# A change to a kernel

A Trainium2 kernel in raw Bass. Each change is traced through the code before it is run; then its result is given, and at the end why.

## The inputs

From the reference program:

~~~python
D_MODEL = 1024
BATCH = 1
SEQ = 512
DEPTH = 1
GDN_HEADS = 8
GDN_HEAD_DIM = 128
GDN_WIDTH = GDN_HEADS * GDN_HEAD_DIM
SSD_HEADS = 16
SSD_HEAD_DIM = 64
SSD_WIDTH = SSD_HEADS * SSD_HEAD_DIM
SSD_GROUPS = 2
SSD_STATE = 128
BC_WIDTH = SSD_GROUPS * SSD_STATE
MIX_WIDTH = GDN_WIDTH + SSD_WIDTH
CONV_K = 7
CHUNK = 64
N_EXPERTS = 16
EXPERT_FF = 512
EC_FACTOR = 2
EPS = 1e-6
DT_MIN = 1e-3
DT_MAX = 0.1
CONV_CH = 3 * GDN_WIDTH + SSD_WIDTH + 2 * BC_WIDTH
GATE_CH = GDN_WIDTH + SSD_WIDTH
SCALAR_CH = 4 * GDN_HEADS + 2 * SSD_HEADS
PROJ_OUT = CONV_CH + GATE_CH + SCALAR_CH
F32 = jnp.float32
DEPTH_2 = 2
HEAD_DIM = 64
MLA_HEADS = 6
MLA_NOPE = 64
MLA_ROPE = 32
MLA_V = 64
MLA_Q_LORA = 256
MLA_KV_LORA = 128
NSA_HEADS = 6
NSA_KV_HEADS = 2
NSA_GROUP = NSA_HEADS // NSA_KV_HEADS
NSA_BRANCHES = 3
CMP_LEN = 32
CMP_STRIDE = 16
CMP_HIDDEN = 128
SEL_LEN = 64
SEL_TOPK = 16
WINDOW = 512
SB_HEADS = 4
D_MIX = MLA_HEADS * MLA_V + NSA_HEADS * HEAD_DIM + SB_HEADS * HEAD_DIM
def setup_inputs(seed=0):
    out = dict(first_inputs(seed))
    for name, value in second_inputs(seed + 1).items():
        if name != "x":
            out[name + "_2"] = value
    return out
def setup_inputs(seed=0):
    import zlib
    import numpy as np
    out = dict(_drawn_inputs(seed))
    spreads = {}
    factors = {'conv_b': 3.464,
     'gdn_norm_w': 4.628,
     'ssd_D': 6.873,
     'ssd_norm_w': 3.528,
     'norm2_w': 3.378,
     'ffn1_norm_2': 4.707,
     'mix_norm_2': 4.656,
     'mla_q_norm_2': 8.0,
     'mla_kv_norm_2': 8.0,
     'nsa_gate_bias_2': 5.224,
     'nsa_cmp_pos_k_2': 8.0,
     'ffn2_norm_2': 5.405,
     'final_norm_2': 8.184,
     'nsa_cmp_pos_v_2': 4.308}
    for name, (base, spread) in spreads.items():
        noise = np.random.default_rng([zlib.crc32(name.encode()), seed]).standard_normal(out[name].shape)
        drawn = base * np.exp(spread * noise) if base else spread * noise
        out[name] = __import__('jax').numpy.asarray(drawn.astype(out[name].dtype))
    for name, factor in factors.items():
        out[name] = (out[name] * factor).astype(out[name].dtype)
    return out
~~~

## The kernel

This version passes the check below. Parts that the changes do not touch are left out, as marked.

~~~python
from contextlib import ExitStack, contextmanager
import concourse.bass as bass
import numpy as np
from concourse import mybir
F32 = mybir.dt.float32
F32R = mybir.dt.float32r
U8 = mybir.dt.uint8
ALU = mybir.AluOpType
ACT = mybir.ActivationFunctionType
AX = mybir.AxisListType.X
P = 128
T = 512
D = 1024
KD = D // P
NT = T // P
SLAB = 2048
SLOTS = 4
# ... lines 18 to 23 left out
NE = 16
EF = 512
CAP = 64
FF = 2816
FT = FF // P
# ... lines 29 to 46 left out
        self.eng, self.sem, self.n = eng, sem, 0
# ... lines 48 to 51 left out
def cut(buf, at, *shape):
    n = int(np.prod(shape))
    flat = buf[:, at:at + n]
    if len(shape) == 1:
        return flat
    names = "abcd"[:len(shape)]
    return flat.rearrange(f"p ({' '.join(names)}) -> p {' '.join(names)}", **dict(zip(names, shape)))
def tok(t):
    return slice(t * P, (t + 1) * P)
def slab_landed(pe, landed, i):
    pe.wait_ge(landed[i % SLOTS], 16 * (i // SLOTS + 1))
def product(pe, out, weights, moving, n=KD):
    for k in range(n):
        ins = pe.matmul(out, weights(k), moving(k), start=(k == 0), stop=(k == n - 1))
    return ins
def columns(m, i, half, width=P):
# ... lines 68 to 75 left out
        def _(act):
            for k in range(tiles):
                if k >= 2:
                    act.wait_ge(summed, k - 1)
                act.activation(sq[:, k % 2, :], src[:, k, :], ACT.Square).then_inc(squared, 1)
            act.wait_ge(mean, 1)
            act.activation(rstd, rstd, ACT.Sqrt).then_inc(rooted, 1)
        @block.tensor
        def _(pe):
            for k in range(tiles):
                pe.wait_ge(squared, k + 1)
                pe.matmul(m.ps[:, 0, :], m.ones, sq[:, k % 2, :], start=(k == 0),
                          stop=(k == tiles - 1)).then_inc(summed, 1)
# ... lines 89 to 98 left out
def ffn_stage(nc, m, name, gain, slabs, scale):
    with ExitStack() as ctx:
# ... lines 101 to 109 left out
        with stage(nc, m, name) as (block, sem):
            landed = sem(2)
            hi_done, split, gated, used, silued, multiplied, hid_hi_done, hidden = sem(8)
# ... lines 113 to 135 left out
            def _(act):
# ... lines 137 to 153 left out
                def up(n, q=None):
# ... lines 155 to 164 left out
                def down(j, q=None):
                    w_part(ups + j + 2, j if q is None else q)
                ups_then_downs(act, up, down, lambda j: down(j, 0), downs - 2)
            @block.vector
            def _(dve):
# ... lines 170 to 184 left out
                def up(n, q=None):
# ... lines 186 to 194 left out
                def down(j, q=None):
                    w_part(ups + j + 2, j if q is None else q)
# ... lines 197 to 202 left out
            def _(pool):
                pool.wait_ge(chain, 1)
                for k in range(KD):
                    if k >= 2:
                        pool.wait_ge(x_done, k - 1)
                    pool.tensor_tensor(tmp[:, k % 2, :], m.resid[:, k, :], rstd, ALU.mult).then_inc(scaled, 1)
            @block.tensor
            def _(pe):
                def parts(out, w, q, x, start, stop):
                    pairs = ((w_hi, x[0]), (w_hi, x[1]), (w_lo, x[0]))
# ... lines 213 to 219 left out
                def up(n, q=None):
# ... lines 221 to 224 left out
                    for part, done in ((0, gated), (1, used)):
                        for k in range(KD):
                            if isinstance(n, int) and n == 0 and part == 0:
                                pe.wait_ge(x_done, k + 1)
                            at = k * 2 * P + part * P
# ... lines 230 to 232 left out
                def down(j, q=None, final=False):
# ... lines 234 to 253 left out
def down_stage(nc, m, name, slabs, first, src, tiles, scale):
    n_slabs = tiles // 2
    with ExitStack() as ctx:
# ... lines 257 to 260 left out
        with stage(nc, m, name) as (block, sem):
            landed = sem(SLOTS)
            hi_done, split, used, banked = sem(4)
            @block.sync
            def _(sp):
                for i in range(n_slabs):
                    if i >= SLOTS:
                        sp.wait_ge(split, 2 * (i - SLOTS + 1))
                    sp.dma_start(m.ring[:, i % SLOTS, :], slabs[first + i]).then_inc(landed[i % SLOTS], 16)
# ... lines 270 to 293 left out
            def _(pe):
                for i in range(n_slabs):
                    q, final = i % 2, i == n_slabs - 1
                    pe.wait_ge(split, 2 * i + 2)
                    for o in range(KD):
                        for r in range(2):
                            at = slice(r * D + o * P, r * D + (o + 1) * P)
# ... lines 301 to 307 left out
def constants():
# ... lines 309 to 316 left out
    def rope(rot, starts, width):
        half = rot // 2
        turn = np.zeros((P, P), np.float32)
# ... lines 320 to 355 left out
        def _(sp):
            sp.dma_start(w, io["w_scal"]).then_inc(loaded, 16)
            sp.dma_start(bias, io["scal_bias"].partition_broadcast(P)).then_inc(loaded, 16)
            sp.dma_start(a_log, io["scal_a_log"].partition_broadcast(P)).then_inc(loaded, 16)
# ... lines 360 to 424 left out
def mixer_tiles(nc, m, name, slabs, group, columns_in, n_conv, n_gate, c, gate, copies):
    tiles = n_conv + n_gate
    with stage(nc, m, name) as (block, sem):
        landed = sem(SLOTS)
        projected, steps, cols_in, gate_read, silued = sem(5)
        @block.sync
        def _(sp):
            sp.dma_start(m.cols, columns_in).then_inc(cols_in, 16)
            for i in range(tiles // 2):
                if i >= SLOTS:
                    sp.wait_ge(projected, 2 * (i - SLOTS + 1))
                sp.dma_start(m.ring[:, i % SLOTS, :], slabs[group * (tiles // 2) + i])\
                    .then_inc(landed[i % SLOTS], 16)
        @block.gpsimd
        def _(pool):
            for dst, src in copies:
                pool.tensor_copy(dst, src)
# ... lines 442 to 451 left out
        def _(dve):
            dve.wait_ge(cols_in, 16)
            done = 0
            for a in range(0, n_conv, 2):
                two = (a, a + 1)
                done = convolve(dve, m, [m.ps[:, n, :] for n in two], [c[:, n, :] for n in two],
# ... lines 458 to 460 left out
        def _(act):
            for n in range(n_conv):
                act.wait_ge(steps, 14 * (n // 2 + 1))
                act.activation(c[:, n, :], c[:, n, :], ACT.Silu)
            for n in range(n_gate):
                act.wait_ge(projected, n_conv + n + 1)
                act.activation(gate[:, n, :], m.ps[:, (n_conv + n) % 8, :], ACT.Silu)
def gdn_pair(nc, m, io, hp):
    w = m.work
    c = cut(w, 0, 6, T)
    gate = cut(w, 6 * T, 2, T)
    at = [8 * T]
# ... lines 473 to 482 left out
    upto, after = (m.upto_f, m.upto_b), (m.after_f, m.after_b)
# ... lines 484 to 490 left out
        def _(act):
            for n in range(4):
                act.activation(sq[:, n, :, :], c[:, n, :].rearrange("p (t i) -> p t i", t=NT), ACT.Square)\
                    .then_inc(squared, 1)
            for n in range(4):
                act.wait_ge(shifted, n + 1)
                act.activation(sq[:, n, :, :], sq[:, n, :, :], ACT.Sqrt).then_inc(rooted, 1)
        @block.tensor
        def _(pe):
            for n in range(4):
                pe.wait_ge(squared, n + 1)
                pe.matmul(m.ps[:, n, :], m.ones, sq[:, n, :, :].rearrange("p t i -> p (t i)"), start=True,
                          stop=True).then_inc(summed, 1)
# ... lines 504 to 518 left out
    with stage(nc, m, "gdn_tokens") as (block, sem):
        turned, laid, rowed, chain, freed, decays, decayed = sem(7)
        @block.gpsimd
        def _(pool):
            for i, (d, hh) in enumerate(chains):
                pool.tensor_tensor(x[:, i, :, :], m.ident.unsqueeze(1).to_broadcast([P, NT, P]),
                                   wide(cur["beta"][:, :, d, hh]), ALU.mult).then_inc(laid, 1)
            for i, (d, hh) in enumerate(chains):
                pool.tensor_tensor(gu[:, i, :, :], upto[d].unsqueeze(1).to_broadcast([P, NT, P]),
                                   wide(cur["g"][:, :, d, hh]), ALU.mult).then_inc(laid, 1)
        @block.tensor
        def _(pe):
            for n in range(4):
                for t in range(NT):
                    ins = pe.transpose(m.ps[:, n, tok(t)], c[:, 2 + n, tok(t)], m.ident)
                ins.then_inc(turned, 1)
# ... lines 535 to 545 left out
        def _(dve):
            by_chunk = lambda bank: m.ps[:, bank, :].rearrange("p (t i) -> p t i", t=NT)
            for i, (d, hh) in enumerate(chains):
                dve.wait_ge(turned, hh + 1)
# ... lines 550 to 553 left out
                dve.wait_ge(turned, 2 + hh + 1)
# ... lines 555 to 568 left out
        def _(act):
            for i in range(4):
                for half, dst in ((0, q_dec), (1, dec)):
                    act.wait_ge(decays, 2 * i + half + 1)
                    act.activation(dst[:, i, :, :].rearrange("p t i -> p (t i)"), m.ps[:, 2 * i + half, :],
                                   ACT.Exp).then_inc(decayed, 1)
# ... lines 575 to 577 left out
        def _(pe):
            for i, (d, hh) in enumerate(chains):
                for bank, rhs in ((i, lambda t: kb[:, i, t, :]), (4 + i, lambda t: c[:, hh, tok(t)])):
                    for t in range(NT):
                        ins = pe.matmul(m.ps[:, bank, tok(t)], c[:, 2 + hh, tok(t)], rhs(t), start=True,
                                        stop=True)
                    ins.then_inc(scored, 1)
# ... lines 585 to 595 left out
        def _(pool):
            for piece in (x, xt):
                for i in range(4):
                    pool.tensor_copy(piece[:, i, :, :], m.ident.unsqueeze(1).to_broadcast([P, NT, P]))
    with stage(nc, m, "gdn_inverse") as (block, sem):
        first, copied, filled, updated = sem(4)
        levels = 7
        @block.tensor
        def _(pe):
            for l in range(levels):
                for i in range(4):
# ... lines 607 to 611 left out
                    ins.then_inc(first, 1)
# ... lines 613 to 623 left out
        def _(act):
            for l in range(levels):
                for i in range(4):
                    act.wait_ge(first, 4 * l + i + 1)
                    act.activation(xp[:, i, :, :].rearrange("p t i -> p (t i)"), m.ps[:, 2 * i, :], ACT.Copy)\
                        .then_inc(copied, 1)
# ... lines 630 to 642 left out
    with stage(nc, m, "gdn_recurrence") as (block, sem):
# ... lines 644 to 685 left out
        def _(act):
# ... lines 687 to 690 left out
            for s in range(NT):
# ... lines 692 to 698 left out
                for d in range(2):
                    t = s if d == 0 else NT - 1 - s
                    act.activation(o[:, 2 * d:2 * d + 2, t, :],
                                   m.ps[:, ob[e], 2 * d * P:(2 * d + 2) * P].rearrange("p (h i) -> p h i", h=2),
                                   ACT.Copy).then_inc(o_read, 1)
# ... lines 704 to 720 left out
    with stage(nc, m, "gdn_out") as (block, sem):
        added, squared, summed, shifted, rooted, chain = sem(6)
        both = [o[:, hh, :, :].rearrange("p t i -> p (t i)") for hh in range(2)]
        back = [o[:, 2 + hh, :, :].rearrange("p t i -> p (t i)") for hh in range(2)]
        @block.scalar
        def _(act):
            for hh in range(2):
                act.wait_ge(added, hh + 1)
                act.activation(back[hh], both[hh], ACT.Square).then_inc(squared, 1)
            for hh in range(2):
                act.wait_ge(shifted, hh + 1)
                act.activation(back[hh], back[hh], ACT.Sqrt).then_inc(rooted, 1)
        @block.tensor
        def _(pe):
            for hh in range(2):
                pe.wait_ge(squared, hh + 1)
                pe.matmul(m.ps[:, hh, :], m.ones, back[hh], start=True, stop=True).then_inc(summed, 1)
        @block.vector
        def _(dve):
            link = Chain(dve, chain)
            for hh in range(2):
                dve.tensor_tensor(both[hh], both[hh], back[hh], ALU.add).then_inc(added, 1)
# ... lines 743 to 752 left out
def ssd_group(nc, m, io, g):
    w = m.work
    c, gate = cut(w, 0, 6, T), cut(w, 6 * T, 4, T)
    at = [10 * T]
# ... lines 757 to 768 left out
    upto, after = (m.upto_f, m.upto_b), (m.after_f, m.after_b)
# ... lines 770 to 775 left out
    with stage(nc, m, "ssd_tokens") as (block, sem):
        turned, crossed = sem(2)
        @block.tensor
        def _(pe):
            for bank, n in enumerate((0, 2, 3, 4, 5)):
                for t in range(NT):
                    ins = pe.transpose(m.ps[:, bank, tok(t)], c[:, n, tok(t)], m.ident)
                ins.then_inc(turned, 1)
# ... lines 784 to 787 left out
        def _(act):
            act.wait_ge(turned, 1)
            act.activation(b_tok.rearrange("p t i -> p (t i)"), m.ps[:, 0, :], ACT.Copy)
        @block.vector
        def _(dve):
            for j in range(4):
                dve.wait_ge(turned, j + 2)
# ... lines 795 to 807 left out
        def _(pe):
            for s in range(NT - 1):
                for d in range(2):
                    t = steps_of(d)[s]
                    pe.matmul(m.ps[:, 2 * s + d, :], b_tok[:, t, :], x_out[:, d, t, :], start=True,
                              stop=True).then_inc(fresh, 1)
# ... lines 814 to 829 left out
    with stage(nc, m, "ssd_heads") as (block, sem):
        laid, decays, decayed, scored, y_done, chain, y_read = sem(7)
# ... lines 832 to 841 left out
        def _(pe):
            for j in range(5):
# ... lines 844 to 855 left out
                if i >= 2:
                    pe.wait_ge(y_read, i - 1)
# ... lines 858 to 873 left out
        def _(act):
            for n in range(16):
                if n >= 8:
                    act.wait_ge(y_done, n // 4 - 1)
                for half, dst in ((0, c_dec), (1, score)):
                    act.wait_ge(decays, 2 * n + half + 1)
# ... lines 880 to 882 left out
        def _(dve):
            link = Chain(dve, chain)
            def out(i):
# ... lines 886 to 888 left out
                ins.then_inc(y_read, 1)
                dve.wait_ge(y_read, i + 1)
# ... lines 891 to 906 left out
        def _(act):
            for i in range(4):
                act.activation(sq[:, i, :], y[:, i, :], ACT.Square).then_inc(squared, 1)
            act.wait_ge(mean, 1)
            act.activation(rstd, rstd, ACT.Sqrt).then_inc(rooted, 1)
        @block.tensor
        def _(pe):
            for i in range(4):
                pe.wait_ge(squared, i + 1)
                ins = pe.matmul(m.ps[:, 0, :], m.ones, sq[:, i, :], start=(i == 0), stop=(i == 3))
            ins.then_inc(summed, 1)
# ... lines 918 to 927 left out
def experts(nc, m, io):
# ... lines 929 to 937 left out
    xs = m.mixed[:, :, :].rearrange("p a b -> p (a b)").rearrange("p (k s) -> p k s", k=KD)
    by_expert = lambda a: a.unsqueeze(2).to_broadcast([P, NT, NE])
    with stage(nc, m, "route") as (block, sem):
        loaded, logits, exped, shifted, normed, turned, placed, back, chain = sem(9)
        @block.sync
        def _(sp):
            sp.dma_start(router, io["w_router"]).then_inc(loaded, 16)
        @block.tensor
        def _(pe):
# ... lines 947 to 954 left out
            ins.then_inc(turned, 1)
# ... lines 956 to 960 left out
        def _(act):
            act.wait_ge(shifted, 1)
            act.activation(affinity, affinity, ACT.Exp).then_inc(exped, 1)
        @block.vector
        def _(dve):
# ... lines 966 to 975 left out
            dve.wait_ge(turned, 1)
# ... lines 977 to 986 left out
    with stage(nc, m, "pick") as (block, sem):
        turned, copied, picked, weighted, gathered, put_done, freed, put_read = sem(8)
        @block.vector
        def _(dve):
# ... lines 991 to 995 left out
            for n in range(16):
                dve.wait_ge(gathered, n + 1)
                k, half = divmod(n, 2)
# ... lines 999 to 1005 left out
        def _(pool):
            for t in range(NT):
                pool.wait_ge(picked, t + 1)
                pool.tensor_tensor(weighed[:, t, :].rearrange("p (e s) -> p e s", e=NE),
                                   pick[:, t, :].rearrange("p (e s) -> p e s", e=NE),
                                   affinity[:, t, :].unsqueeze(2).to_broadcast([P, NE, CAP]),
                                   ALU.mult).then_inc(weighted, 1)
        @block.scalar
        def _(act):
            for n in range(8):
                act.wait_ge(turned, n + 1)
                t, half = divmod(n, 2)
                act.activation(x_tok[:, t, half * T:(half + 1) * T], m.ps[:, n % 4, :], ACT.Copy)\
                    .then_inc(copied, 1)
            for n in range(1, 16, 2):
                act.wait_ge(gathered, n + 1)
                k, half = divmod(n, 2)
                act.activation(xs[:, k, half * T:(half + 1) * T], m.ps[:, 4 + n % 4, :], ACT.Copy)\
                    .then_inc(copied, 1)
            for pair in range(1, NE // 2, 2):
                act.wait_ge(put_done, pair + 1)
                act.activation(put[:, pair, :], m.ps[:, pair % 4, :], ACT.Copy).then_inc(copied, 1)
        @block.tensor
        def _(pe):
            for n in range(8):
                if n >= 4:
                    pe.wait_ge(copied, n - 3)
                t, half = divmod(n, 2)
                for k in range(4):
                    ins = pe.transpose(m.ps[:, n % 4, tok(k)], m.xT[:, 4 * half + k, tok(t)], m.ident)
                ins.then_inc(turned, 1)
            pe.wait_ge(copied, 8)
            pe.wait_ge(picked, NT)
            for n in range(16):
                k, half = divmod(n, 2)
                if n >= 4:
                    pe.wait_ge(freed if n % 2 == 0 else copied, (n - 4) // 2 + 1 + (8 if n % 2 else 0))
                product(pe, m.ps[:, 4 + n % 4, :], lambda t: x_tok[:, t, tok(k)],
                        lambda t: pick[:, t, half * T:(half + 1) * T], NT).then_inc(gathered, 1)
            pe.wait_ge(weighted, NT)
            for pair in range(NE // 2):
                if pair >= 4:
                    pe.wait_ge(put_read if pair % 2 == 0 else copied,
                               (pair - 4) // 2 + 1 + (16 if pair % 2 else 0))
# ... lines 1050 to 1129 stand in the diff
        def _(pe):
            for k in range(KD):
                product(pe, m.ps[:, k, :], lambda pair: y[:, pair, tok(k)], lambda pair: put[:, pair, :],
                        NE // 2).then_inc(done, 1)
        @block.vector
        def _(dve):
            for k in range(KD):
                dve.wait_ge(done, k + 1)
                dve.tensor_tensor(m.resid[:, k, :], m.ps[:, k, :], m.resid[:, k, :], ALU.add)
MLA_H, NSA_H, SB_H = 6, 6, 4
HD = 64
NOPE, ROPE = 64, 32
QK = NOPE + ROPE
NCMP = T // 16 - 1
CMP_LEN = 32
GATES = 3 * NSA_H
C_Q, C_KV, K_PE, N_Q, N_KC, N_KS, N_KW, N_VC, S_Q, S_K, TILES2 = 0, 2, 3, 4, 7, 8, 9, 10, 11, 13, 15
V_SEL, V_WIN, V_SB = 0, 2 * HD, 4 * HD
@contextmanager
def mixer2_memory(nc, m):
    with ExitStack() as ctx:
        def sb(what, *shape):
            return ctx.enter_context(nc.sbuf_tensor(f"mix2_{what}", [P, *shape], F32))
        b = Buffers()
        b.col = m.col
        m.ring = sb("ring", SLOTS, SLAB)
        m.norm_tmp = sb("norm_tmp", 3 * T)
        b.projected = sb("projected", TILES2 * T)
        b.f = cut(b.projected, 0, TILES2, T)
        b.v = sb("values", NT, T)[:, :, :]
# ... lines 1160 to 1162 left out
def heads_memory(nc, m, b):
    with nc.sbuf_tensor("mix2_heads_out", [P, NT * D + 4096], F32) as o, \
            nc.sbuf_tensor("mix2_work", [P, 10752], F32) as w:
# ... lines 1166 to 1169 left out
        b.hidden, b.tmp = cut(w, 2272, 4 * NCMP), cut(w, 2400, 4 * NCMP)
# ... lines 1171 to 1181 left out
def project2(nc, m, b, slabs):
    n_slabs = 10
    x = m.ring[:, 2:4, :].rearrange("p s n -> p (s n)").rearrange("p (k t) -> p k t", k=KD)
    with ExitStack() as ctx:
# ... lines 1186 to 1189 left out
        with stage(nc, m, "mix_project") as (block, sem):
            landed = sem(2)
            x_hi_done, x_done, hi_done, split, projected, read_v, read_a = sem(7)
            @block.sync
            def _(sp):
                for i in range(n_slabs):
                    if i >= 2:
                        sp.wait_ge(split, i - 1)
                    sp.dma_start(m.ring[:, i % 2, :], slabs[i]).then_inc(landed[i % 2], 16)
            @block.tensor
            def _(pe):
                xs = lambda k, at=slice(0, T): (x_hi[:, k, at], x_lo[:, k, at])
# ... lines 1202 to 1204 left out
                for n in range(TILES2 + 1):
                    i, at = n // 2, n % 2 * P
# ... lines 1207 to 1229 left out
            def _(act):
                def hi_part(i):
                    act.wait_ge(landed[i % 2], 16 * (i // 2 + 1))
                    if i >= 2:
                        act.wait_ge(projected, 2 * (i - 1))
                    act.activation(w_hi[:, i % 2, :], m.ring[:, i % 2, :], ACT.Copy).then_inc(hi_done, 1)
                hi_part(0)
                for k in range(KD):
                    act.activation(x_hi[:, k, :], x[:, k, :], ACT.Copy).then_inc(x_hi_done, 1)
                hi_part(1)
                for i in range(n_slabs - 2):
                    n = 2 * i + 1
                    if n < TILES2:
                        act.wait_ge(projected, n + 1)
                        act.activation(b.f[:, n, :], m.ps[:, n % 4, :], ACT.Copy).then_inc(read_a, 1)
# ... lines 1245 to 1274 left out
def rope_stage(nc, m, name, tiles, tmp, after=None):
    with stage(nc, m, name) as (block, sem):
        turned, read, scaled, chain, done, swapped = sem(6)
        @block.tensor
        def _(pe):
            for n, (x, turn, _, _) in enumerate(tiles):
                if n >= 4:
                    pe.wait_ge(read, n - 3)
                rows = x.shape[0]
                pe.matmul(m.ps[0:rows, n % 4, :], turn[0:rows, 0:rows], x, start=True, stop=True)\
                    .then_inc(turned, 1)
        @block.gpsimd
        def _(pool):
            for n, (x, _, cos, _) in enumerate(tiles):
                pool.wait_ge(turned, n + 1)
                pool.tensor_tensor(x, x, cos[0:x.shape[0]], ALU.mult).then_inc(scaled, 1)
        @block.vector
        def _(dve):
            for n, (x, _, _, sin) in enumerate(tiles):
                rows = x.shape[0]
                dve.wait_ge(turned, n + 1)
# ... lines 1296 to 1299 left out
                dve.tensor_tensor(x, x, tmp[0:rows, n % 2, :], ALU.add).then_inc(done, 1)
        if after:
            @block.sync
            def _(sp):
                sp.wait_ge(done, len(tiles))
                for dst, src in after:
                    sp.dma_start(dst, src).then_inc(swapped, 16)
                sp.wait_ge(swapped, 16 * len(after))
def mla_project(nc, m, b, slabs):
    with stage(nc, m, "mla_project") as (block, sem):
        ring = m.ring[:, 0, :]
        landed, projected, read_v, read_a = sem(4)
# ... lines 1312 to 1314 left out
        def _(sp):
            sp.dma_start(m.ring[:, 0, :], slabs[10]).then_inc(landed, 16)
        @block.tensor
        def _(pe):
            pe.wait_ge(landed, 16)
# ... lines 1320 to 1343 left out
        def _(act):
            for h in range(MLA_H):
                act.wait_ge(projected, 2 * h + 2)
                act.activation(b.k[0:NOPE, h, :], m.ps[0:NOPE, (2 * h + 1) % 4, :], ACT.Copy).then_inc(read_a, 1)
        @block.gpsimd
        def _(pool):
            for h in range(MLA_H):
                pool.tensor_copy(b.k[NOPE:QK, h, :], b.f[NOPE:QK, K_PE, :])
def compress(nc, m, b, slabs):
    with stage(nc, m, "compress") as (block, sem):
        landed = sem(4)
        blocks_in, hidden_done, cleared, cubed, tanhed, ready, small_done, chain = sem(8)
        @block.sync
        def _(sp):
            for i in range(4):
                sp.dma_start(m.ring[:, i, :], slabs[11 + i]).then_inc(landed[i], 16)
        @block.gpsimd
        def _(pool):
            for n in range(2):
                for g in range(2):
                    pool.memset(b.blocks[g * HD:(g + 1) * HD, n, :, (1 - g) * NCMP:(2 - g) * NCMP], 0.0)\
                        .then_inc(cleared, 1)
        @block.vector
        def _(dve):
            link = Chain(dve, chain)
            for n, (tile, pos) in enumerate(((N_KC, "pos_k"), (N_VC, "pos_v"))):
                x = b.f[:, tile, :].rearrange("p (n l) -> p l n", l=16)
                for g in range(2):
                    rows, at = slice(g * HD, (g + 1) * HD), slice(g * NCMP, (g + 1) * NCMP)
# ... lines 1373 to 1378 left out
            hid, tmp = b.hidden, b.tmp
# ... lines 1380 to 1382 left out
            dve.tensor_tensor(tmp, tmp, hid, ALU.mult).then_inc(cubed, 1)
            dve.wait_ge(tanhed, 1)
            link(dve.tensor_scalar(tmp, tmp, 0.5, 0.5, ALU.mult, ALU.add))
            dve.tensor_tensor(hid, hid, tmp, ALU.mult).then_inc(ready, 1)
# ... lines 1387 to 1390 left out
        def _(act):
            act.wait_ge(cubed, 1)
            act.activation(b.tmp, b.tmp, ACT.Tanh, scale=0.7978845608028654).then_inc(tanhed, 1)
        @block.tensor
        def _(pe):
            for n in range(2):
                pe.wait_ge(blocks_in, 4 * n + 4)
                pe.wait_ge(cleared, 2 * n + 2)
                for l in range(CMP_LEN):
                    if l % 16 == 0:
                        pe.wait_ge(landed[2 * n + l // 16], 16)
# ... lines 1402 to 1406 left out
            hid = b.hidden.rearrange("p (n c) -> p n c", n=4)
# ... lines 1408 to 1414 left out
def attention_items(m, b):
# ... lines 1416 to 1422 left out
    for h in range(NSA_H):
        g, rows = h // 3, slice(h % 2 * HD, h % 2 * HD + HD)
        for i in range(NT):
            q = b.f[rows, N_Q + h // 2, tok(i)]
            out = b.o[:, i, (MLA_H + h) * HD:(MLA_H + h + 1) * HD]
            gate = lambda n: b.gates[:, i, 3 * h + n:3 * h + n + 1]
# ... lines 1429 to 1439 left out
def attention(nc, m, b):
    items = attention_items(m, b)
    with stage(nc, m, "attention") as (block, sem):
        scored, maxed, exped, turned, copied, summed, out_done, chain = sem(8)
        n_items = len(items)
        @block.tensor
        def _(pe):
            for step in range(n_items + 3):
# ... lines 1448 to 1455 left out
                if 0 <= n < n_items:
# ... lines 1457 to 1464 left out
                    ins.then_inc(turned, 1)
# ... lines 1466 to 1477 left out
        def _(act):
            for step in range(n_items + 2):
                n = step
                if n < n_items:
                    it = items[n]
                    act.wait_ge(maxed, n + 1)
                    if n >= 4:
                        act.wait_ge(turned, n - 3)
# ... lines 1486 to 1491 left out
                if 0 <= n < n_items:
                    it = items[n]
                    act.wait_ge(turned, n + 1)
                    if n >= 2:
                        act.wait_ge(summed, n - 1)
                    rows, width = min(P, it["width"]), P * len(it["v"])
                    act.activation(b.prob_t[0:rows, n % 2, 0:width], m.ps[0:rows, 4 + n % 2, 0:width],
                                   ACT.Copy).then_inc(copied, 1)
        @block.vector
        def _(dve):
# ... lines 1502 to 1511 left out
            for n in range(n_items + 3):
# ... lines 1513 to 1515 left out
                if it:
                    at, mask = it["mask"]
# ... lines 1518 to 1532 left out
                        by_done = marked(dve.tensor_tensor(old_stats[:, 3:4], old_stats[:, 3:4], old["gate"],
                                                           ALU.mult))
# ... lines 1535 to 1550 left out
def stick_breaking(nc, m, b, pair):
# ... lines 1552 to 1562 left out
    with stage(nc, m, f"sticks_{pair}") as (block, sem):
        scored, absed, logged, rem_done, suffixed, added, exped, masked, summed, chain, scaled, mins = sem(12)
        @block.tensor
        def _(pe):
            for e, t in units:
                rows = slice(e * HD, (e + 1) * HD)
# ... lines 1569 to 1588 left out
        def _(act):
            for n, (e, t) in enumerate(units):
                act.wait_ge(scored, n + 1)
                act.activation(rem(e, t), bank(e, t), ACT.Copy, scale=scale).then_inc(scaled, 1)
# ... lines 1593 to 1605 left out
        def _(dve):
# ... lines 1607 to 1624 left out
            for e in range(2):
                dve.wait_ge(summed, e + 1)
                at = (MLA_H + NSA_H + 2 * pair + e) * HD
                dve.tensor_copy(b.o[:, :, at:at + HD],
                                m.ps[:, NT * e, 0:NT * HD].rearrange("p (t n) -> p t n", t=NT))
def turn_stage(nc, m, name, src, dst):
    with stage(nc, m, name) as (block, sem):
        turned = sem()
        @block.tensor
        def _(pe):
            for k in range(KD):
                for t in range(NT):
                    ins = pe.transpose(m.ps[:, k, tok(t)], src[:, t, tok(k)], m.ident)
                ins.then_inc(turned, 1)
        @block.vector
        def _(dve):
            for k in range(0, KD, 2):
                dve.wait_ge(turned, k + 1)
                dve.tensor_copy(dst[:, k, :], m.ps[:, k, :])
        @block.scalar
        def _(act):
            for k in range(1, KD, 2):
                act.wait_ge(turned, k + 1)
                act.activation(dst[:, k, :], m.ps[:, k, :], ACT.Copy)
def mixer2(nc, m, io, l):
    slabs = io["w_mix2"][l]
    with mixer2_memory(nc, m) as b:
# ... lines 1652 to 1654 left out
        with nc.sbuf_tensor("mix2_turned", [P, KD, T], F32) as turned:
# ... lines 1656 to 1674 left out
def layer(nc, m, io, l):
    with stage(nc, m, "layer_in") as (block, sem):
        loaded = sem()
        @block.sync
        def _(sp):
            sp.dma_start(m.layer_cols, io["layer_cols"][l]).then_inc(loaded, 16)
            sp.dma_start(m.gate_bias, io["gate_bias"][l].partition_broadcast(P)).then_inc(loaded, 16)
            sp.wait_ge(loaded, 32)
# ... lines 1683 to 1685 left out
def memory(nc, ctx):
# ... lines 1687 to 1690 left out
    m.ps = ctx.enter_context(nc.psum_tensor("psum", [P, 8, T], F32))
    m.resid = sb("resid", KD, T)
    floats, _ = constants()
    m.const = sb("const", sum(v.shape[1] for v in floats.values()))
    at = 0
# ... lines 1696 to 1699 left out
    m.ident, m.ones, m.causal = view["ident"], view["ones"], view["causal"]
# ... lines 1701 to 1705 left out
    m.gains, at = {}, 0
# ... lines 1707 to 1711 left out
    m.col, at = {}, 0
# ... lines 1713 to 1717 left out
def mixer_memory(nc, m, name, first=False):
# ... lines 1719 to 1722 left out
        m.ring_flat = sb("ring", SLOTS * SLAB)
        m.ring = m.ring_flat[:, :].rearrange("p (s n) -> p s n", s=SLOTS)
# ... lines 1725 to 1744 left out
def work_memory(nc, m, name, width=41 * T):
    with nc.sbuf_tensor(f"{name}_work", [P, width], F32) as m.work:
# ... lines 1747 to 1749 left out
def as_columns(v):
    return np.ascontiguousarray(np.asarray(v).reshape(-1, P).T)
def column_slabs(w, width=256):
    n = w.shape[1] // width
    k = w.shape[0] // P
    return np.ascontiguousarray(w.reshape(k, P, n, width).transpose(2, 1, 0, 3).reshape(n, P, k * width))
def row_slabs(w, rows=2):
    n = w.shape[0] // (rows * P)
    return np.ascontiguousarray(w.reshape(n, rows, P, w.shape[1]).transpose(0, 2, 1, 3).reshape(n, P, -1))
def layout_first(a):
    w_in = a["w_in"][0]
    conv = np.concatenate([a["conv_w"][0], a["conv_b"]], 0)
    q, k, v, xs, b, c = np.split(np.arange(3 * D + D + 512), [D, 2 * D, 3 * D, 4 * D, 4 * D + 256])
    gate, z = 4608 + np.arange(D), 4608 + D + np.arange(D)
    s = 6656
    scal = np.concatenate([s + np.arange(16), s + 16 + np.arange(8), s + 32 + np.arange(16),
                           s + 24 + np.arange(8), s + 48 + np.arange(16)])
    two = lambda x, g: x[g * 256:(g + 1) * 256]
    gdn = [np.concatenate([two(q, g), two(k, g), two(v, g), two(gate, g)]) for g in range(4)]
    ssd = [np.concatenate([b[g * P:(g + 1) * P], c[g * P:(g + 1) * P], xs[g * 512:(g + 1) * 512],
                           z[g * 512:(g + 1) * 512]]) for g in range(2)]
    def conv_cols(cols):
        return conv[:, cols[:6 * P]].reshape(8, 6, P).transpose(2, 1, 0).reshape(P, 48)
    gdn_cols = np.zeros((4, P, 64), np.float32)
    ssd_cols = np.zeros((2, P, 64), np.float32)
    for g in range(4):
        gdn_cols[g, :, :48] = conv_cols(gdn[g])
    for g in range(2):
        ssd_cols[g, :, :48] = conv_cols(ssd[g])
        ssd_cols[g, :, 48:52] = np.repeat(a["ssd_D"][0, 8 * g:8 * g + 8], 64).reshape(4, P).T
        ssd_cols[g, :, 52:56] = as_columns(a["ssd_norm_w"][0, 512 * g:512 * g + 512])
    ga, gb, sa, sb_ = a["gdn_A_log"][0], a["gdn_dt_bias"][0], a["ssd_A_log"][0], a["ssd_dt_bias"][0]
    return {
        "w_gdn": column_slabs(w_in[:, np.concatenate(gdn)]),
        "w_ssd": column_slabs(w_in[:, np.concatenate(ssd)]),
        "w_scal": np.ascontiguousarray(w_in[:, scal].reshape(KD, P, 64).transpose(1, 0, 2)),
        "scal_bias": np.concatenate([np.zeros(16, np.float32), gb[0], sb_[0], gb[1], sb_[1]]),
        "scal_a_log": np.concatenate([ga[0], sa[0], ga[1], sa[1]]),
        "gdn_cols": gdn_cols, "ssd_cols": ssd_cols,
        "w_out_1": row_slabs(a["w_out"][0]),
        "gains": np.concatenate([as_columns(a["norm1_w"][0]), as_columns(a["norm2_w"][0]),
                                 as_columns(a["final_norm_w"]), as_columns(a["gdn_norm_w"][0]),
                                 as_columns(a["final_norm_2"])], 1),
# ... lines 1793 to 1803 stand in the diff
        "w_experts": expert_slabs(a["w_gate"][0], a["w_up"][0], a["w_down"][0]),
    }
def ffn_slabs(gate, up, down):
    k = D // P
    both = np.stack([gate.reshape(k, P, FT, P), up.reshape(k, P, FT, P)], 3)
    return np.concatenate([both.transpose(2, 1, 0, 3, 4).reshape(FT, P, SLAB), row_slabs(down)])
def layout_second(a):
    mix, cols = [], []
    z = lambda *s: np.zeros(s, np.float32)
    for l in range(LAYERS):
        w = a["w_in_2"][l]
        part = dict(zip(("c_q", "c_kv", "k_pe", "q", "kc", "vc", "ks", "vs", "kw", "vw", "gate", "sq", "sk", "sv"),
                        np.split(w, np.cumsum([256, 128, 32, 384, 128, 128, 128, 128, 128, 128, 18, 256, 256]), 1)))
        k_pe = np.concatenate([z(D, NOPE), part["k_pe"], z(D, P - QK)], 1)
        gate = np.concatenate([part["gate"], z(D, P - GATES)], 1)
        tiles = np.concatenate([part["c_q"], part["c_kv"], k_pe, part["q"], part["kc"], part["ks"], part["kw"],
                                part["vc"], part["sq"], part["sk"], gate], 1)
        by_token = np.concatenate([part["vs"], part["vw"], part["sv"]], 1)
        by_token = by_token.reshape(2, 4, P, T).transpose(0, 2, 1, 3).reshape(2, P, SLAB)
        uq = a["mla_w_uq_2"][l].reshape(2, P, MLA_H * QK).transpose(1, 0, 2).reshape(P, -1)
        mla = np.concatenate([uq, a["mla_w_ukv_2"][l], z(P, SLAB - 1920)], 1)[None]
        cmp = []
        for n in ("k", "v"):
            w1 = a[f"nsa_cmp_w1_{n}_2"][l].reshape(2, 16, HD, P).transpose(0, 2, 1, 3).reshape(2, HD, SLAB)
            cmp.append(np.concatenate([w1, w1], 1))
        mix.append(np.concatenate([column_slabs(tiles), by_token, mla, *cmp, row_slabs(a["w_out_2"][l])]))
        twice = lambda x: np.concatenate([x.T, x.T], 0)
        cols.append(np.concatenate([
            as_columns(a["ffn1_norm_2"][l]), as_columns(a["mix_norm_2"][l]), as_columns(a["ffn2_norm_2"][l]),
# ... lines 1833 to 1835 left out
    return {
        "w_ffn1": np.stack([ffn_slabs(a["ffn1_w_gate_2"][l], a["ffn1_w_up_2"][l], a["ffn1_w_down_2"][l])
                            for l in range(LAYERS)]),
        "w_ffn2": np.stack([ffn_slabs(a["ffn2_w_gate_2"][l], a["ffn2_w_up_2"][l], a["ffn2_w_down_2"][l])
                            for l in range(LAYERS)]),
        "w_mix2": np.stack(mix), "layer_cols": np.stack(cols), "gate_bias": a["nsa_gate_bias_2"],
# ... lines 1842 to 1845 left out
def start_stage(nc, m, io):
    x = cut(m.work, 0, NT, D)
    mask_in = cut(m.work, NT * D, m.masks.shape[1])
    with stage(nc, m, "start") as (block, sem):
        x_in, const_in, turned, turned_b = sem(4)
        @block.sync
        def _(sp):
            sp.dma_start(m.const[:, :], io["const_f"]).then_inc(const_in, 16)
            sp.dma_start(x, io["x_in"].rearrange("(t p) d -> p t d", p=P)).then_inc(x_in, 16)
            sp.dma_start(mask_in, io["level_masks"]).then_inc(const_in, 16)
            sp.dma_start(m.gain_buf[:, :], io["gains"]).then_inc(const_in, 16)
            sp.wait_ge(const_in, 48)
        @block.tensor
        def _(pe):
            pe.wait_ge(const_in, 48)
            pe.wait_ge(x_in, 16)
            for k in range(KD):
                for t in range(NT):
                    ins = pe.transpose(m.ps[:, k, tok(t)], x[:, t, tok(k)], m.ident)
                ins.then_inc(turned, 1)
        @block.gpsimd
        def _(pool):
            pool.wait_ge(const_in, 48)
            pool.tensor_copy(m.masks[:, :], mask_in)
        @block.vector
        def _(dve):
            for k in range(0, KD, 2):
                dve.wait_ge(turned, k + 1)
                dve.tensor_copy(m.resid[:, k, :], m.ps[:, k, :])
        @block.scalar
        def _(act):
            for k in range(1, KD, 2):
                act.wait_ge(turned, k + 1)
                act.activation(m.resid[:, k, :], m.ps[:, k, :], ACT.Copy)
def end_stage(nc, m, out):
    by_token = cut(m.work, 0, NT, D)
    with stage(nc, m, "end") as (block, sem):
        turned, copied_v, copied_a, stored = sem(4)
        @block.tensor
        def _(pe):
            for n in range(2 * NT):
                t, half = divmod(n, 2)
                for k in range(4):
                    ins = pe.transpose(m.ps[:, n, tok(k)], m.resid[:, 4 * half + k, tok(t)], m.ident)
                ins.then_inc(turned, 1)
        @block.vector
        def _(dve):
            for t in range(NT):
                dve.wait_ge(turned, 2 * t + 1)
                dve.tensor_copy(by_token[:, t, 0:T], m.ps[:, 2 * t, :]).then_inc(copied_v, 1)
        @block.scalar
        def _(act):
            for t in range(NT):
                act.wait_ge(turned, 2 * t + 2)
                act.activation(by_token[:, t, T:D], m.ps[:, 2 * t + 1, :], ACT.Copy).then_inc(copied_a, 1)
        @block.sync
        def _(sp):
            for t in range(NT):
                sp.wait_ge(copied_v, t + 1)
                sp.wait_ge(copied_a, t + 1)
                sp.dma_start(out[t * P:(t + 1) * P, :], by_token[:, t, :]).then_inc(stored, 16)
            sp.wait_ge(stored, 16 * NT)
# ... lines 1908 to 1932 left out
def kernel(**inputs):
# ... lines 1934 to 1937 left out
    io = {n: nc.dram_tensor(n, v.shape, mybir.dt.from_np(v.dtype), kind="ExternalInput").ap()
          for n, v in arrays.items()}
    io["out"] = nc.dram_tensor("out", (T, D), F32, kind="ExternalOutput").ap()
# ... lines 1941 to 1943 left out
~~~

## The check

Each version is built for the chip and then run in the instruction-level simulator with its race detector on. The run must end, and the outputs must be finite and agree with the reference within bounds. A version can fail by a data race, a semaphore race, a deadlock, NaN or inf, wrong values, a read of memory that it has not written, or a refusal by the build. The simulator fills memory that was never written with NaN and refuses most reads of bytes that still belong to an earlier tile.

## Change 1, to the kernel above

~~~diff
--- before.py
+++ after.py
@@ -1050,80 +1050,99 @@
                 for t in range(NT):
                     ins = pe.transpose(m.ps[:, pair % 4, tok(t)], weighed[:, t, tok(pair)], m.ident)
                 ins.then_inc(put_done, 1)
-    hid, silu = cut(w, 16384, 2, 4 * CAP), cut(w, 16384 + 512, 2, 4 * CAP)
+    hid, silu, hid_t = (cut(w, 16384 + 2 * T * n, 2, T) for n in range(3))
     y = cut(w, 0, NE // 2, D)
     spare = m.xT[:, :, :].rearrange("p k t -> p (k t)")
-    ring = [m.ring[:, s, :] for s in range(SLOTS)] + [spare[:, s * SLAB:(s + 1) * SLAB] for s in range(2)]
+    ring = [m.ring[:, s, :] for s in range(SLOTS)] + [spare[:, s * SLAB:(s + 1) * SLAB] for s in range(2)] + \
+           [cut(w, 8192 + s * SLAB, SLAB) for s in range(2)]
     slots = len(ring)
+    pairs = NE // 2
     with stage(nc, m, "experts") as (block, sem):
         landed = sem(slots)
-        slabs_done, silued, hidden, y_read = sem(4)
-        def repeat(eng, body):
-            body(0, True)
-            with eng.Fori(1, NE // 2) as i:
-                body(i, False)
+        used, silued, hidden, turned, turned_read, y_read = sem(6)
+        gate_done = lambda i: 6 * i + 2 - 2 * (i > 0)
+        up_done = lambda i: gate_done(i) + 2
+        down_done = lambda i: up_done(i + 1) + 2 if i + 1 < pairs else 6 * pairs
         @block.sync
         def _(sp):
-            def body(i, first):
-                for s in range(12):
-                    if not first or s >= slots:
-                        sp.wait_ge(slabs_done, 12 * i + s - slots + 1)
-                    sp.dma_start(ring[s % slots], io["w_experts"][12 * i + s]).then_inc(landed[s % slots], 16)
-            repeat(sp, body)
-        @block.tensor
-        def _(pe):
-            def slab(i, s):
-                pe.wait_ge(landed[s % slots], 16 * (12 // slots) * i + 16 * (s // slots + 1))
-            def weights(s, k, f):
-                return ring[s % slots].rearrange("p (k n) -> p k n", k=KD)[:, k, f * P:(f + 1) * P]
-            def body(i, first):
-                for e in range(2):
-                    if not first:
-                        pe.wait_ge(hidden, 2 * i - 1 + e)
-                    for s in range(4):
-                        slab(i, 4 * e + s)
+            for n in range(12 * pairs):
+                if n >= slots:
+                    i, part = divmod(n - slots, 12)
+                    done = (gate_done(i) - 1, gate_done(i), up_done(i) - 1, up_done(i), down_done(i) - 1, down_done(i))
+                    sp.wait_ge(used, done[part // 2])
+                sp.dma_start(ring[n % slots], io["w_experts"][n]).then_inc(landed[n % slots], 16)
+        @block.tensor
+        def _(pe):
+            def slab(n):
+                pe.wait_ge(landed[n % slots], 16 * (n // slots + 1))
+                return ring[n % slots]
+            def gate_or_up(i, part):
+                for s in range(2):
+                    both = [slab(12 * i + 4 * part + 2 * s + e).rearrange("p (k n) -> p k n", k=4) for e in range(2)]
+                    for k in range(4):
+                        for e in range(2):
+                            ins = pe.matmul(m.ps[e * CAP:(e + 1) * CAP, 2 * (i % 2) + part, :],
+                                            xs[:, 4 * s + k, (2 * i + e) * CAP:(2 * i + e + 1) * CAP], both[e][:, k, :],
+                                            start=(s == 0 and k == 0), stop=(s == 1 and k == 3))
+                    ins.then_inc(used, 1)
+            def turn(i):
+                pe.wait_ge(hidden, i + 1)
+                if i:
+                    pe.wait_ge(turned_read, i)
+                for f in range(NT):
+                    ins = pe.transpose(m.ps[:, 4, tok(f)], hid[:, i % 2, tok(f)], m.ident)
+                ins.then_inc(turned, 1)
+            def down(i):
+                pe.wait_ge(turned_read, i + 1)
+                if i:
+                    pe.wait_ge(y_read, i)
+                for s in range(2):
+                    both = [slab(12 * i + 8 + 2 * s + e).rearrange("p (r n) -> p r n", r=2) for e in range(2)]
+                    for r in range(2):
+                        f = 2 * s + r
                         for half in range(2):
-                            f = 2 * (s % 2) + half
-                            ins = product(pe, m.ps[:, 2 * e + s // 2, f * CAP:(f + 1) * CAP],
-                                          lambda k: weights(4 * e + s, k, half),
-                                          lambda k: xs[:, k, bass.ds((2 * i + e) * CAP, CAP)])
-                        ins.then_inc(slabs_done, 1)
-                if not first:
-                    pe.wait_ge(y_read, 2 * i)
-                for e in range(2):
-                    pe.wait_ge(hidden, 2 * i + e + 1)
-                    for s in range(2):
-                        slab(i, 8 + 2 * e + s)
-                        rows = ring[(8 + 2 * e + s) % slots].rearrange("p (r n) -> p r n", r=2)
-                        for r in range(2):
-                            f = 2 * s + r
-                            for half in range(2):
-                                ins = pe.matmul(m.ps[e * CAP:(e + 1) * CAP, 4 + half, :],
-                                                hid[:, e, f * CAP:(f + 1) * CAP],
-                                                rows[:, r, half * T:(half + 1) * T], start=(f == 0),
-                                                stop=(f == 3))
-                        ins.then_inc(slabs_done, 1)
-            repeat(pe, body)
-        @block.scalar
-        def _(act):
-            def body(i, first):
-                for e in range(2):
-                    act.wait_ge(slabs_done, 12 * i + 4 * e + 2)
-                    act.activation(silu[:, e, :], m.ps[:, 2 * e, 0:4 * CAP], ACT.Silu).then_inc(silued, 1)
-                act.wait_ge(slabs_done, 12 * i + 12)
+                            for e in range(2):
+                                ins = pe.matmul(m.ps[e * CAP:(e + 1) * CAP, 5 + half, :],
+                                                hid_t[:, i % 2, f * P + e * CAP:f * P + (e + 1) * CAP],
+                                                both[e][:, r, half * T:(half + 1) * T], start=(f == 0), stop=(f == 3))
+                    ins.then_inc(used, 1)
+            for i in range(pairs + 1):
+                if i < pairs:
+                    if i >= 2:
+                        pe.wait_ge(hidden, i - 1)
+                    gate_or_up(i, 0)
+                if i:
+                    turn(i - 1)
+                if i < pairs:
+                    gate_or_up(i, 1)
+                if i:
+                    down(i - 1)
+        @block.scalar
+        def _(act):
+            def put_out(i):
+                act.wait_ge(used, down_done(i))
                 for half in range(2):
-                    act.activation(y[:, i, half * T:(half + 1) * T], m.ps[:, 4 + half, :], ACT.Copy)\
-                        .then_inc(y_read, 1)
-            repeat(act, body)
-        @block.vector
-        def _(dve):
-            def body(i, first):
-                for e in range(2):
-                    dve.wait_ge(slabs_done, 12 * i + 4 * e + 4)
-                    dve.wait_ge(silued, 2 * i + e + 1)
-                    dve.tensor_tensor(hid[:, e, :], silu[:, e, :], m.ps[:, 2 * e + 1, 0:4 * CAP], ALU.mult)\
-                        .then_inc(hidden, 1)
-            repeat(dve, body)
+                    ins = act.activation(y[:, i, half * T:(half + 1) * T], m.ps[:, 5 + half, :], ACT.Copy)
+                ins.then_inc(y_read, 1)
+            for i in range(pairs):
+                act.wait_ge(used, gate_done(i))
+                if i >= 2:
+                    act.wait_ge(hidden, i - 1)
+                act.activation(silu[:, i % 2, :], m.ps[:, 2 * (i % 2), :], ACT.Silu).then_inc(silued, 1)
+                if i:
+                    put_out(i - 1)
+            put_out(pairs - 1)
+        @block.vector
+        def _(dve):
+            for i in range(pairs):
+                if i >= 2:
+                    dve.wait_ge(turned, i - 1)
+                dve.wait_ge(silued, i + 1)
+                dve.wait_ge(used, up_done(i))
+                dve.tensor_tensor(hid[:, i % 2, :], silu[:, i % 2, :], m.ps[:, 2 * (i % 2) + 1, :], ALU.mult)\
+                    .then_inc(hidden, 1)
+                dve.wait_ge(turned, i + 1)
+                dve.tensor_copy(hid_t[:, i % 2, :], m.ps[:, 4, :]).then_inc(turned_read, 1)
     with stage(nc, m, "scatter") as (block, sem):
         done, chain = sem(2)
         @block.tensor
@@ -1793,11 +1812,10 @@
     }
 def expert_slabs(gate, up, down):
     e = gate.shape[0]
-    g, u = (np.stack([column_slabs(x[i]) for i in range(e)]) for x in (gate, up))
-    d = np.stack([row_slabs(down[i]) for i in range(e)])
-    g, u, d = (x.reshape(e // 2, 2, 2, P, SLAB) for x in (g, u, d))
-    order = [g[:, 0], u[:, 0], g[:, 1], u[:, 1], d[:, 0], d[:, 1]]
-    return np.ascontiguousarray(np.stack(order, 1).reshape(e * 6, P, SLAB))
+    g, u = (x.reshape(e, 2, 4, P, EF).transpose(0, 1, 3, 2, 4).reshape(e // 2, 2, 2, P, SLAB) for x in (gate, up))
+    d = np.stack([row_slabs(down[i]) for i in range(e)]).reshape(e // 2, 2, 2, P, SLAB)
+    both = [x.transpose(0, 2, 1, 3, 4).reshape(e // 2, 4, P, SLAB) for x in (g, u, d)]
+    return np.ascontiguousarray(np.concatenate(both, 1).reshape(e * 6, P, SLAB))
 def layout_experts(a):
     return {
         "w_router": np.ascontiguousarray(a["w_router"][0].reshape(KD, P, NE).transpose(1, 0, 2)),
~~~

### Trace

1. The hunks, in order.
   - Buffers: `hid`, `silu` and `hid_t` become `[2, T]` cuts of `w` at 16384, 17408 and 18432. `ring` gains two slabs cut from `w` at 8192 and 10240. `pairs` is added.
   - Semaphores: `used, silued, hidden, turned, turned_read, y_read` replace four. The helpers `gate_done`, `up_done` and `down_done` give counts of `used`. The `Fori` loops go.
   - SP: 96 slab loads, gated by `used`.
   - PE: `gate_or_up` into banks 0 to 3, `turn` into bank 4, `down` into banks 5 and 6, in a skewed loop.
   - ACT: Silu from bank 0 or 2, `put_out` from banks 5 and 6.
   - DVE: the product from bank 1 or 3, then the copy of bank 4 to `hid_t`.
   - Host: `expert_slabs` is reordered.

2. Space and aliasing. Each of the three cuts is 2*512 = 1024 floats, so they end at 19456. `work_memory` defaults to 41*512 = 20992. `y` takes 0 to 8192 and the ring slabs 8192 to 12288. The offsets of `put`, `pick` and `weighed` and the call that sets the width are left out. The scatter reads `put`, so `put` must stay clear of these ranges; the printed lines do not decide that. Nothing printed contradicts it.

3. Does the host order match the indices? `gate` is `[16, 1024, 512]`; it is reshaped to (e, s, k, p, n) and transposed to (e, s, p, k, n), so a slab is `[P, 4*512]`. It is then taken as (pair, e, s), and the transpose makes it (pair, s, e), index 2*s + e. The PE reads `12 * i + 4 * part + 2 * s + e` viewed as `k=4`, with the stationary operand at `4 * s + k`. These agree. For `down`, `row_slabs` gives two slabs of two 128-row blocks per expert, index 8 + 2*s + e, with f = 2*s + r. These agree too.

4. Are the matmuls legal? `xs` gives K = 128 and M = 64, the moving operand has 512 columns, and the output is 64 partitions of one 2 KiB bank. Could the second expert's `start` clear the first's partial sum? The Trainium skill's PSUM page says `first_mm` clears the bank only over the 32-partition quadrants the matmul writes. Expert 0 writes quadrants 0 and 1 and expert 1 writes 2 and 3, so each group keeps its bits. The four transposes into bank 4 accumulate nothing, so their clearing of bits is harmless.

5. Counts of `used`. PE order is gate(0), up(0), gate(1), turn(0), up(1), down(0), gate(2), and so on, with two increments per gate, up or down phase and none in a turn.
   - i = 0: gate 1, 2; up 3, 4. `gate_done(0)` = 2, `up_done(0)` = 4.
   - i = 1: gate 5, 6; up 7, 8; down(0) 9, 10. `gate_done(1)` = 6+2-2 = 6, `up_done(1)` = 8, `down_done(0)` = 10.
   - i = 4: gate(4) ends at 24, up(4) at 26, down(3) at 28. The formulas give 24, 26, 28.
   - Last: gate(7) 42, up(7) 44, down(6) 46, down(7) 48. `down_done(7)` = 6*8 = 48.
   The helpers name the true counts.

6. Does any load overwrite a slab still being read? `len(ring)` is 4 + 2 + 2 = 8, where `spare` is 8*512 = 4096 floats, exactly two slabs. For n = 8, the old slab is 0, part 0, and the wait is `used >= gate_done(0) - 1` = 1, reached after slabs 0 and 1 are read. For n = 15, the old slab is 7, part 7, and the wait is `up_done(0)` = 4. No overwrite arises, since every wait names the last reader of the slot.

7. Are those waits reachable, given that the PE reads slabs out of load order? SP loads in order of n: g0 is 0-3, u0 4-7, d0 8-11, g1 12-15, u1 16-19. The PE consumes u1 before d0, because the loop calls `gate_or_up(i, 1)` and then `down(i - 1)`. Values by hand:
   - n = 0 to 7 load without a wait.
   - n = 8, 9 wait for 1; n = 10, 11 for 2; n = 12, 13 for 3; n = 14, 15 for 4. The PE reaches 4 after up(0), so all of these are issued.
   - All eight slots now hold d0 (slots 0-3) and g1 (slots 4-7).
   - n = 16: `divmod(16 - 8, 12)` = (0, 8), so `done[4]` = `down_done(0) - 1` = 9. SP stops at `sp.wait_ge(used, 9)`.

8. The PE from there. At i = 1 there is no `hidden` wait before gate(1), since i < 2. Gate(1) reads slabs 12 to 15, in slots 4 to 7, with thresholds `16 * (n // 8 + 1)` = 32, met by the second load. `used` becomes 6.
   Turn(0) waits for `hidden >= 1`. ACT passes `used >= 2` and increments `silued`; DVE passes `silued >= 1` and `used >= 4` and writes `hid[:, 0]`. So turn(0) runs and sets `turned` to 1, and DVE copies bank 4 out.
   Then `gate_or_up(1, 1)` calls `slab(12 + 4 + 0)` = `slab(16)`, which waits for `landed[0] >= 16 * 3` = 48.

9. Can `landed[0]` reach 48? Slot 0 is loaded by n = 0, 8 and 16. The first two bring 32. The third sits behind the wait for `used >= 9`. The ninth increment is the first of down(0), which the PE issues only after up(1), whose first action is the wait for 48. `used` stands at 6. No other engine increments `used` or `landed[0]`. The cycle is closed: SP waits for down(0), and the PE waits for SP's slab 16 before it can reach down(0). SP issues in program order, and slabs 17 to 19 lie behind the same wait in any case.

10. Could something else release it? ACT passes `used >= 6` for pair 1, sets `silued` to 2 and stops in `put_out(0)` at `used >= 10`. DVE at i = 1 passes `silued >= 2` and stops at `used >= 8`. Both depend on the PE. The stop is certain and independent of timing.

11. Is a race met before that point? Banks up to the stop:
   - Gate(0) writes bank 0, and ACT reads it after `used >= 2` while up(0) writes bank 1.
   - DVE reads bank 1 after `used >= 4` while gate(1) writes bank 2.
   - ACT reads bank 2 after 6, and turn(0) writes bank 4.
   - DVE's copy of bank 4 follows `turned >= 1`.
   - `hid_t` has no reader yet.
   Each pair in flight sits on separate banks. DVE's product takes one PSUM input and one SBUF input, which the Trainium skill's PSUM page allows. The semaphore `landed[0]` gets its second load only after `used >= 1`, which follows the PE's own wait for the first, so no two loads of one slot share a wait.

12. Weighing. Layout, counts, accumulation and banks hold. Eight slots are filled by d0 and g1 while the PE demands u1 before it frees d0. That stop occurs on every schedule at the second pair, and the hidden offset of `put` would only matter in the scatter that is never reached. The forecast is a deadlock in the experts stage.

Verdict before the run: it deadlocks (chance of passing: 3 in 100).

### Result

The version deadlocked.

~~~text
DeadlockException: Deadlock detected!
simulate(): machine quiescent with 9 timeline(s) still parked — deadlock:
  Core 0: PE waits for SP, SP waits for ACT, ACT waits for PE.
  The program has branches, so an instruction said to be still to come may never run.
  Core 0: PE is stuck at I-3988 (EventSemaphore, just before kernel.py:1084): signal_0 (Sem100) is 32 and must be >= 48. SP I-3761 (DMACopy, kernel.py:1073) would add 16, but SP is stuck at it; 205 more instructions would add to it.
  Core 0: SP is stuck at I-3761 (DMACopy, kernel.py:1073): signal_8 (Sem108) is 6 and must be >= 9. ACT I-4968 (Activation, kernel.py:164) would add 1, but comes 86 instructions after I-4477, where ACT is stuck; 61 more instructions would add to it.
  Core 0: ACT is stuck at I-4477 (Activation, kernel.py:1125): signal_8 (Sem108) is 6 and must be >= 10. PE I-3996 (Matmult, kernel.py:1084) would add 1, but comes 8 instructions after I-3988, where PE is stuck; 61 more instructions would add to it.
  Core 0: DVE is stuck at I-4527 (TensorTensor, kernel.py:1142): signal_8 (Sem108) is 6 and must be >= 8. ACT I-4968 (Activation, kernel.py:164) would add 1, but comes 86 instructions after I-4477, where ACT is stuck; 61 more instructions would add to it.
  Core 0: PL is stuck at I-4579 (EventSemaphore, just after kernel.py:44):
~~~

## Trying a fix

Step 9 found it: PE's wait for 48 on `landed[0]` (Sem100, at 32) and SP's for 9 on `used` (Sem108, at 6) block each other. SP must load in PE order, u1 before d0; that keeps the change's delay of `down`.

~~~diff
--- before.py
+++ after.py
@@ -1064,12 +1064,13 @@
         up_done = lambda i: gate_done(i) + 2
         down_done = lambda i: up_done(i + 1) + 2 if i + 1 < pairs else 6 * pairs
+        place = lambda i, part: 2 * ((gate_done, up_done, down_done)[part](i) - 2)
+        source = {place(i, part): 12 * i + 4 * part for i in range(pairs) for part in range(3)}
         @block.sync
         def _(sp):
             for n in range(12 * pairs):
                 if n >= slots:
-                    i, part = divmod(n - slots, 12)
-                    done = (gate_done(i) - 1, gate_done(i), up_done(i) - 1, up_done(i), down_done(i) - 1, down_done(i))
-                    sp.wait_ge(used, done[part // 2])
-                sp.dma_start(ring[n % slots], io["w_experts"][n]).then_inc(landed[n % slots], 16)
+                    sp.wait_ge(used, (n - slots) // 2 + 1)
+                sp.dma_start(ring[n % slots], io["w_experts"][source[n - n % 4] + n % 4])\
+                    .then_inc(landed[n % slots], 16)
         @block.tensor
         def _(pe):
@@ -1079,5 +1080,5 @@
             def gate_or_up(i, part):
                 for s in range(2):
-                    both = [slab(12 * i + 4 * part + 2 * s + e).rearrange("p (k n) -> p k n", k=4) for e in range(2)]
+                    both = [slab(place(i, part) + 2 * s + e).rearrange("p (k n) -> p k n", k=4) for e in range(2)]
                     for k in range(4):
                         for e in range(2):
@@ -1098,5 +1099,5 @@
                     pe.wait_ge(y_read, i)
                 for s in range(2):
-                    both = [slab(12 * i + 8 + 2 * s + e).rearrange("p (r n) -> p r n", r=2) for e in range(2)]
+                    both = [slab(place(i, 2) + 2 * s + e).rearrange("p (r n) -> p r n", r=2) for e in range(2)]
                     for r in range(2):
                         f = 2 * s + r
~~~

Positions now run g0 0, u0 4, g1 8, u1 12, d0 16, and d7 ends at 95. Each load waits only for the slab eight positions earlier, which PE reads before it needs the new one, so the cycle is gone. The 24 keys of `source` cover all 96 slabs, and host order stays. The remaining risk is later pairs and the scatter, not reached before: `put` likely lies at 12288 to 16384, clear of the new cuts. Chance of passing: 88 in 100.

The patched version passed the check.

The pass confirms that the cycle is gone and that later pairs and the scatter finish with values in bounds; the patched version was not run on a chip. It cures the fault, and the delay of `down` stays. Two phrases of the try are off. The first eight loads wait for nothing, and each later wait, `(n - slots) // 2 + 1`, is for the pair of slabs that holds the one eight positions earlier. "SP must load in PE order" is too strict, for another choice of slots could break the cycle as well. The place of `put` was a guess, because the lines that set it are left out.

## Why change 1 failed

One in-order loader must not wait for a slot that the user frees only after it has read the slab being loaded or one queued behind it. The rule comes from the code. Before the change PE read the slabs in the order in which SP loaded them, so every wait named an earlier read. A chip would hang too: the Trainium skill's page on debugging hangs lists unsatisfiable semaphore waits as a cause (not run).

The trace in hindsight. The forecast was right. Step 9 decided it, on the ground of steps 7 and 8. Step 10's stops for ACT and DVE are in the message as well. Step 9's "No other engine increments `used`" holds for the stage; the ACT instruction that the message names for Sem108 comes 86 instructions after ACT's own stop, and its line 164 lies in `ffn_stage`, so it belongs to a later stage. Step 2 left the place of `put` open, because its lines are left out. The patched version keeps the same cuts of `w`, so that doubt closes for the simulator only.

To carry over. When a change makes the consumer take slabs in a new order, simulate the in-order loader against it slot by slot. Find the first load whose wait needs the read of a slab that is used later than the one being loaded or one queued behind it.
